# A change to a kernel

A Trainium2 kernel in raw Bass. Each change is traced through the code before it is run; then its result is given, and at the end why.

## The inputs

From the reference program:

~~~python
D_MODEL = 1024
BATCH = 1
SEQ = 512
DEPTH = 1
HEAD_DIM = 64
NSA_HEADS = 8
NSA_KV_HEADS = 2
NSA_GROUP = NSA_HEADS // NSA_KV_HEADS
SB_HEADS = 8
CMP_LEN = 32
CMP_STRIDE = 16
CMP_HIDDEN = 256
SEL_LEN = 64
SEL_TOPK = 4
WINDOW = 512
Q_BLOCK = 128
N_BUCKETS = 32
MAX_DISTANCE = 128
D_FF = 4 * D_MODEL
EPS = 1e-6
NEG = -1e30
FORCE_BONUS = 1e4
NSA_Q_W = NSA_HEADS * HEAD_DIM
NSA_KV_W = NSA_KV_HEADS * HEAD_DIM
SB_W = SB_HEADS * HEAD_DIM
SPLITS = (NSA_Q_W, 6 * NSA_KV_W, 3 * NSA_HEADS, 3 * SB_W, 2 * D_MODEL)
IN_COLS = sum(SPLITS)
kernel_name = 'hybrid_nsa_stickbreaking_block'
_drawn_inputs = setup_inputs
def setup_inputs(seed: int = 0) -> dict:
    key = jax.random.key(seed)
    ks = jax.random.split(key, 20)
    def nrm(k, shape, scale):
        return jax.random.normal(k, shape, jnp.float32) * scale
    flat_in = CMP_LEN * HEAD_DIM
    return {
        'x': nrm(ks[0], (BATCH, SEQ, D_MODEL), 1.0),
        'norm_attn': 1.0 + nrm(ks[1], (DEPTH, D_MODEL), 0.1),
        'w_in': nrm(ks[2], (DEPTH, D_MODEL, IN_COLS), D_MODEL ** -0.5),
        'rel_bias': nrm(ks[3], (N_BUCKETS, NSA_HEADS), 0.5),
        'cmp_k_pe': nrm(ks[4], (DEPTH, CMP_LEN, HEAD_DIM), 0.1),
        'cmp_k_w1': nrm(ks[5], (DEPTH, flat_in, CMP_HIDDEN), flat_in ** -0.5),
        'cmp_k_b1': nrm(ks[6], (DEPTH, CMP_HIDDEN), 0.02),
        'cmp_k_w2': nrm(ks[7], (DEPTH, CMP_HIDDEN, HEAD_DIM), CMP_HIDDEN ** -0.5),
        'cmp_v_pe': nrm(ks[8], (DEPTH, CMP_LEN, HEAD_DIM), 0.1),
        'cmp_v_w1': nrm(ks[9], (DEPTH, flat_in, CMP_HIDDEN), flat_in ** -0.5),
        'cmp_v_b1': nrm(ks[10], (DEPTH, CMP_HIDDEN), 0.02),
        'cmp_v_w2': nrm(ks[11], (DEPTH, CMP_HIDDEN, HEAD_DIM), CMP_HIDDEN ** -0.5),
        'w_up_nsa': nrm(ks[12], (DEPTH, NSA_Q_W, D_MODEL), NSA_Q_W ** -0.5),
        'w_up_sb': nrm(ks[13], (DEPTH, SB_W, D_MODEL), SB_W ** -0.5),
        'w_out': nrm(ks[14], (DEPTH, D_MODEL, D_MODEL), D_MODEL ** -0.5),
        'norm_mlp': 1.0 + nrm(ks[15], (DEPTH, D_MODEL), 0.1),
        'w_ff1': nrm(ks[16], (DEPTH, D_MODEL, D_FF), D_MODEL ** -0.5),
        'w_ff2': nrm(ks[17], (DEPTH, D_FF, D_MODEL), D_FF ** -0.5),
        'norm_final': 1.0 + nrm(ks[18], (D_MODEL,), 0.1),
    }
def setup_inputs(seed=0):
    import zlib
    import numpy as np
    out = dict(_drawn_inputs(seed))
    spreads = {}
    factors = {'cmp_k_pe': 24.838, 'cmp_k_b1': 64.0, 'cmp_v_pe': 3.828, 'cmp_v_b1': 8.0}
    for name, (base, spread) in spreads.items():
        noise = np.random.default_rng([zlib.crc32(name.encode()), seed]).standard_normal(out[name].shape)
        drawn = base * np.exp(spread * noise) if base else spread * noise
        out[name] = __import__('jax').numpy.asarray(drawn.astype(out[name].dtype))
    for name, factor in factors.items():
        out[name] = (out[name] * factor).astype(out[name].dtype)
    return out
~~~

## The kernel

This version passes the check below. Parts that the changes do not touch are left out, as marked.

~~~python
import math
from contextlib import ExitStack
import numpy as np
import concourse.bass as bass
from concourse import mybir
F32 = mybir.dt.float32
F32R = mybir.dt.float32r
BF16 = mybir.dt.bfloat16
U32 = mybir.dt.uint32
ALU = mybir.AluOpType
ACT = mybir.ActivationFunctionType
AX = mybir.AxisListType
P = 128
T = 512
D = 1024
KT = D // P
RT = T // P
# ... lines 18 to 20 left out
HG = H // G
PAIRS = 4
# ... lines 23 to 25 left out
CI = CL * DH // P
NB = T // 64
TOPK = 4
BUCKETS = 32
FT = 4 * D // P
# ... lines 31 to 36 stand in the diff
FORCE = 1e4
P_CK, P_CV, P_V, P_KS, P_KW, P_QN = 0, 1, 2, 4, 5, 6
P_SV, P_SQK, P_GM = 10, 14, 22
# ... lines 40 to 48 stand in the diff
GM_SB = 4
UNITS = PAIRS * 2 * G * RT
SB_BEFORE = [24, 8] + [12] * 6
SB_BEHIND = [12, 4] + [0] * 6
NS_AHEAD = 8
NS_LAST = 9
NS_PRODUCTS = [0, 0, 24 - NS_AHEAD] + [2, 4, 3, 4, 4, 4, 3, 4] * 7 + [2, 4, 3, 4, 4] + [8, 6, 4, 0, 0]
# ... lines 56 to 63 left out
def bank_plan():
    order = [(("pan", 0), 0), (("pan", 1), 1), (("v", 0), 2), (("v", 1), 3), ("rms", 6), ("vec0", 7), (("v", 2), 4),
# ... lines 66 to 79 left out
    order += [(("osb", p), 6) for p in range(PAIRS)]
    order += [(("gm", i), 6 if i > GM_SB and i % 2 == 0 else 7) for i in range(16)]
    order += [(("s", u), u % 3) for u in range(UNITS)]
    order += [(("t", u), 3 + u % 2) for u in range(UNITS)]
    order += [(("ons", p), 5) for p in range(PAIRS)]
    for n in range(KT):
# ... lines 86 to 93 stand in the diff
    for name, b in order:
        assert name not in use, name
        use[name] = (b, seen.get(b, 0))
        seen[b] = seen.get(b, 0) + 1
    return use
USE = bank_plan()
GATE_STEPS = gate_steps()
def panel_product(p):
    if P_V <= p < P_V + 2:
        return "v", RT - 1
    if P_SV <= p < P_SV + RING:
        return "pan", p - RING
    if p < P_GM:
        return "pan", p
    if p < P_UP:
        return "gm", p - P_GM
    if p < P_OUT:
# ... lines 111 to 128 stand in the diff
    return p, bg // G, bg % G, r, run
def block_kernel(nc, xT, panels, w_gn, norms, rel_bias, pe, w1, b1, w2, onehot, cst, outT):
    with ExitStack() as ctx:
        top = [nc.sbuf_base + (-nc.sbuf_base) % 64]
        fence = ctx.enter_context(nc.sbuf_tensor("arena", [P, (nc.sbuf_usable_end - top[0] - 256) // 4], F32))
        limit = nc.sbuf_usable_end
        def place(name, shape, dt=F32, at=None):
            size = int(np.prod(shape[1:])) * (2 if dt == BF16 else 4)
            size += (-size) % 64
            start = top[0] if at is None else at
            if at is None:
                top[0] += size
            assert start + size <= limit, (name, start + size - limit)
            return nc.alloc_sbuf_tensor_at(name, shape, dt, offset=start)
        def sem(name):
            return ctx.enter_context(nc.semaphore(name))
        whi = place("whi", [P, RING, 8, P], F32R)
        at_wlo = top[0]
        wlo = place("wlo", [P, RING, 8, P], F32R)
        wraw = [place(f"wraw{i}", [P, 8, P], at=at_wlo + 4096 * i) for i in range(RING)]
        rstd_b = place("rstd_b", [P, T])
        tmp_at = top[0]
        tmp = place("tmp", [P, 2, T])
        ones = place("ones", [P, P])
        nrm = place("nrm", [P, 3, KT])
        epsc = place("epsc", [P, 1])
        onec = place("onec", [P, 1])
        after_kept = top[0]
# ... lines 157 to 162 left out
        at_sbq = top[0]
# ... lines 164 to 167 left out
        at_sbv = top[0]
# ... lines 169 to 247 left out
        def with_suffix(name, at, at_sx):
            n = (at_sx - at) // 4
            t = place(name, [P, n + P], F32R, at=at)
            first = t[:, 2 * T:2 * T + P]
# ... lines 252 to 261 left out
        def probs_tile(run, r):
# ... lines 263 to 265 left out
            last = t[:, RT, P * r:P * r + P]
            return bass.AP(last.tensor, last.offset, [list(last.ap[0]), [-(T + P), r + 1], [1, P]])
        gm2 = place("gm2", [P, 16 - GM_IN_ATT, T], at=at_g)
        mx = [place(f"mx{i}", [P, T], at=at_sbk + 16384 + 2048 * i) for i in range(4)]
        x_res = place("x_res", [P, KT, T], at=at_sbk)
        h2h = place("h2h", [P, KT, T], F32R, at=at_q)
# ... lines 272 to 277 stand in the diff
        full = [sem(f"bank{i}_full") for i in range(8)]
        free = [sem(f"bank{i}_free") for i in range(8)]
        def where(name):
            return name if isinstance(name, list) else USE[name]
        def claim(eng, name):
            b, n = where(name)
            if not (isinstance(n, int) and n == 0):
                eng.wait_ge(free[b], n)
            return bank[b]
        def filled(ins, name):
            ins.then_inc(full[where(name)[0]], 1)
        def result(eng, name):
            b, n = where(name)
            eng.wait_ge(full[b], n + 1)
            return bank[b]
        def emptied(ins, name):
            ins.then_inc(free[where(name)[0]], 1)
        def stored(eng, name):
            b, n = where(name)
            eng.wait_ge(free[b], n + 1)
        x_in = [sem(f"x_in{i}") for i in range(KT)]
        small_in, table_in, cst_in, gn_in, cmp_in = sem("norms_in"), sem("bias_table_in"), sem("constants_in"), sem("gate_weights_in"), sem("cmp_weights_in")
        vec_out, dt_in, x2_in = sem("bias_out"), sem("bias_rows_in"), [sem("cmp_k_tokens_in"), sem("cmp_v_tokens_in")]
        hank_in, xres_in, out_sem = [sem(f"bias_in{i}") for i in range(PAIRS)], sem("residual_in"), sem("out_written")
        w_in = [sem(f"panel_in{i}") for i in range(RING)]
        sv_in = [sem(f"stick_value_panel_in{c}") for c in range(RING)]
        w_hi, w_lo, w_used = sem("panel_hi"), sem("panel_lo"), sem("panel_low_half_used")
        zero_done = sem("zero_halves")
        first_in, first_hi, first_lo = sem("first_half_panel_in"), sem("first_half_panel_hi"), sem("first_half_panel_lo")
        set_done, cast_done = sem("memsets"), sem("const_casts")
        h_hi, h_lo, sq_done, sqs_done = sem("h_hi"), sem("h_lo"), sem("sq_done"), sem("sqsum_done")
        rst, gn_split, gate_st = sem("rstd_ready"), sem("gate_weights_split"), sem("branch_gate_steps")
        t_in, t_hi = sem("scaled_in_bank"), sem("scaled_hi")
        bm_done, hid_act, kc_cp, kc_split = sem("block_matrices"), sem("hidden_gelu"), sem("kc_copied"), sem("kc_split")
        c_bias, c_min, c_sub, c_exp, c_pready, c_link = sem("cmp_bias"), sem("cmp_min"), sem("cmp_less_min"), sem("cmp_exp"), sem("cmp_probs"), sem("cmp_links")
        q_twice, k_twice = sem("stick_queries_twice"), sem("keys_twice")
        zc, ze, zl, zs = sem("z_clamped"), sem("z_exp"), sem("z_log"), sem("softplus")
        zh, zlo, c_acc = sem("softplus_hi"), sem("softplus_lo"), sem("stick_sums")
        o_hi, qm_done = sem("mixer_out_hi"), sem("masked_queries")
# ... lines 317 to 329 stand in the diff
        def stick_pv_done(eng, h):
            result(eng, ("osb", h // 2))
        def sparse_pv_done(eng, run):
            p, br = divmod(run // 2, 2)
            if br:
                result(eng, ("ons", p))
            else:
                eng.wait_ge(s_pv, p + 1)
        def token_pairs(eng, i):
            stored(eng, ("pan", i))
            for g in range(G):
                src = ckv[64 * g:64 * g + 64, i, :]
                eng.dma_start(x2[i][0:64, g, :], src).then_inc(x2_in[i], 16)
                eng.dma_start(x2[i][64:128, g, 0:T - 1], src[:, 1:T]).then_inc(x2_in[i], 16)
        def output(eng, t, n):
            eng.wait_ge(y_fin, KT * t + n + 1)
            eng.dma_start(outT[:, n, HALF[t]], x_res[:, n, HALF[t]]).then_inc(out_sem, 16)
        block = ctx.enter_context(nc.Block())
        @block.sync
        def _(sp):
            def panel(p, i=0):
                if p >= RING:
                    sp.wait_ge(w_used, p - RING + 1 + RING * i)
                sp.dma_start(wraw[p % RING][:], panels[p + RING * i].rearrange("p (k m) -> p k m", k=8)).then_inc(w_in[p % RING], 16)
            def panel_loop(first, last):
                rounds = (last - first) // RING
                with sp.Fori(0, rounds) as i:
                    for j in range(RING):
                        panel(first + j, i)
                for p in range(first + RING * rounds, last):
                    panel(p)
# ... lines 361 to 386 left out
            sp.dma_start(cstb[:], cst[:, 0:2 * P + 2 * T]).then_inc(cst_in, 16)
            sp.dma_start(tables[:], cst[:, 3 * P + 2 * T:]).then_inc(cst_in, 16)
# ... lines 389 to 392 left out
            for c in range(RING):
                sp.dma_start(svraw[c][:], panels[P_SV + c].rearrange("p (k m) -> p k m", k=8)).then_inc(sv_in[c], 16)
            for p in range(P_SQK, P_SQK + RING):
                sp.wait_ge(w_used, p - 2 * RING + 1)
                sp.dma_start(wraw[p % RING][:], panels[p].rearrange("p (k m) -> p k m", k=8)).then_inc(w_in[p % RING], 16)
            panel_loop(P_SQK + RING, P_GM + GM_SB + 4)
            for q in range(PAIRS):
                if q == 2:
                    panel(P_GM + GM_SB + 4)
                stick_pv_done(sp, H - 1 if q >= 2 else H - 3)
                sp.dma_start(hank[:, q], bass.AP(vf.tensor, 3 * P + 2 * T * q, [[1, P], [HG * 2 * T, G], [1, T]])).then_inc(hank_in[q], 16)
            panel_loop(P_GM + GM_SB + 5, P_UP + RING)
            sparse_pv_done(sp, 4 * PAIRS - 1)
# ... lines 406 to 412 stand in the diff
            sp.wait_ge(out_sem, 16 * 2 * KT)
# ... lines 414 to 420 stand in the diff
                ins.then_inc(w_lo, 1)
            for got, done, half in ((first_hi, first_lo, slice(0, 4)), (w_hi, w_lo, slice(4, 8))):
                pool.wait_ge(got, 1)
                nc.gpsimd.tensor_tensor(wlo[:, 0, half], wraw[0][:, half], whi[:, 0, half].bitcast(F32), ALU.subtract).then_inc(done, 1)
            for p in range(RING, P_SV):
                low(p)
            for c in range(RING):
                pool.wait_ge(w_hi, P_SV + c + 1)
# ... lines 429 to 439 stand in the diff
            A = nc.scalar.activation
            def exp_and_ln():
                nc.scalar.preload_act_table_set("natural_log_exp_and_others")
            exp_and_ln()
            act.dma_start(nrm[:], norms).then_inc(small_in, 16)
# ... lines 445 to 454 stand in the diff
                if half == 0:
                    act.wait_ge(w_in[s], landed(p))
                    result(act, panel_product(p - RING))
# ... lines 458 to 469 stand in the diff
            act.wait_ge(small_in, 16)
            for k in range(KT):
                if k == 3:
                    first_half(1, w_in[0], w_hi)
# ... lines 474 to 476 left out
                A(hh[:, k], xs[:, k], ACT.Copy, scale=nrm[:, 0, k:k + 1]).then_inc(h_hi, 1)
                if k == 0:
                    first_half(0, first_in, first_hi)
            for c in range(2):
                act.wait_ge(w_in[P_V + c], 16)
                A(vw_h[:, :, P * c:P * c + P], wraw[P_V + c][:], ACT.Copy).then_inc(w_hi, 1)
            act.wait_ge(gn_in, 16)
            A(vw_h[:, :, 2 * P:VW], gns[:], ACT.Copy).then_inc(gn_split, 1)
            for k in range(KT):
                if k >= 2:
                    act.wait_ge(sqs_done, k - 1)
                A(sqt[:, k % 2], xs[:, k], ACT.Square).then_inc(sq_done, 1)
# ... lines 489 to 588 left out
            for i in range(UNITS + 5):
# ... lines 590 to 608 left out
                if i >= 16 and i % 16 == 4:
                    p = i // 16 - 1
                    A(qn[0][:, p], result(act, ("ons", p))[:], ACT.Copy).then_inc(o_hi, 1)
# ... lines 612 to 618 left out
            for n in range(KT):
                act.wait_ge(mxs, n + 1)
                A(hh[:, n], mx[2 * (n % 2)][:], ACT.Copy).then_inc(m_hi, 1)
                split(P_UP + n + RING)
            for n in range(KT):
                stored(act, ("out", n))
                A(h2h[:, n], x_res[:, n], ACT.Copy, scale=nrm[:, 1, n:n + 1]).then_inc(h2hi, 1)
# ... lines 626 to 656 stand in the diff
            for t in range(2):
                c = HALF[t]
                for n in range(4):
                    stored(act, ("end", t, n))
                    act.wait_ge(y_ss, 4 * t + n + 3)
                    A(fin_sq[:, n % 2, c], x_res[:, 4 + n, c], ACT.Square).then_inc(y_sq, 1)
                ps = result(act, ("rms3", t))
                if t == 0:
                    act.wait_ge(r_lo, FT)
                emptied(A(tmp[:, 0, c], ps[:, c], ACT.Ln, bias=epsc[:], scale=1.0 / D), ("rms3", t))
                stored(act, ("rms3", t))
                A(tmp[:, 0, c], tmp[:, 0, c], ACT.Exp, scale=-0.5).then_inc(rs3, 1)
# ... lines 669 to 671 left out
        def _(dve):
# ... lines 673 to 719 left out
            for i in range(2):
                dve.wait_ge(x2_in[i], 16 * 4)
                for g in range(G):
                    src = x2[i][:, g, :]
                    row = src.ap[0]
# ... lines 725 to 793 left out
            def cmp_probs(r):
# ... lines 795 to 807 left out
                row = c_s[:].ap[0]
# ... lines 809 to 933 left out
            for n in range(KT):
# ... lines 935 to 944 left out
                V.tensor_tensor(a[:], a[:], b[:], ALU.add).then_inc(mxs, 1)
                dve.wait_ge(m_hi, n + 1)
                V.tensor_tensor(hl[:, n], a[:], hh[:, n].bitcast(F32), ALU.subtract).then_inc(m_lo, 1)
            dve.wait_ge(xres_in, 16 * RING)
            def add_sq(n, sq, acc, got, done):
# ... lines 950 to 952 left out
                else:
                    dve.wait_ge(done, n)
                    V.tensor_tensor(acc, acc, sq, ALU.add).then_inc(done, 1)
            for n in range(KT):
                ps = result(dve, ("out", n))
                ins = V.tensor_tensor(x_res[:, n], ps[:], x_res[:, n], ALU.add)
                emptied(ins, ("out", n))
                dve.wait_ge(h2hi, n + 1)
# ... lines 961 to 993 stand in the diff
                dve.wait_ge(rs3, t + 1)
                for n in range(KT):
                    V.scalar_tensor_tensor(out=x_res[:, n, c], in0=x_res[:, n, c], scalar=nrm[:, 2, n:n + 1], in1=tmp[:, 0, c],
                                           op0=ALU.mult, op1=ALU.mult).then_inc(y_fin, 1)
# ... lines 998 to 1001 left out
                    emptied(V.tensor_tensor(x_res[:, 4 + n, c], ps[:, c], x_res[:, 4 + n, c], ALU.add), ("end", t, n))
# ... lines 1003 to 1008 left out
        def _(pe_):
            M = nc.tensor.matmul
            def three(out, lh, ll, rh, rl, start, stop, **kw):
                M(out, ll, rh, start=start, stop=False, **kw)
# ... lines 1013 to 1019 stand in the diff
                        k, a = divmod(m, 3)
                    else:
                        a, k = divmod(m, KT)
                    if m == 0:
                        claim(pe_, name)
                    if m == 0 and p == 0:
                        pe_.wait_ge(first_lo, 1)
                    if m == (12 if p == 0 else 0):
                        pe_.wait_ge(w_lo, p + 1 + more)
                    if ready and a == 0:
# ... lines 1030 to 1036 stand in the diff
            def stick_values(r):
                pe_.wait_ge(w_lo, P_SV + RING)
                o = claim(pe_, ("sv", r))
                rows = slice(P * r, P * r + P)
                for k in range(KT):
# ... lines 1042 to 1044 left out
                    if r == RT - 1 and k >= KT - 2:
                        low.then_inc(w_used, 1)
                        mid.then_inc(w_used, 1)
# ... lines 1048 to 1052 left out
            def rounded(k):
                pe_.wait_ge([first_hi, w_hi][k // 4], 1)
# ... lines 1055 to 1195 left out
            def gate_products(first, count):
                while count:
# ... lines 1198 to 1200 left out
                    first, count = first + n, count - n
# ... lines 1202 to 1309 left out
            for i in range(0, UNITS + 5, 2):
# ... lines 1311 to 1313 left out
                products = sum(NS_PRODUCTS[i:i + 2])
# ... lines 1315 to 1324 left out
            with pe_.Fori(0, KT // RING) as i:
                for n in range(RING):
                    p = P_UP + n
                    s = p % RING
                    for m, (oh, ol) in enumerate((qn, (sq_h, sq_l))):
# ... lines 1330 to 1335 left out
                        if m == 1:
                            low.then_inc(w_used, 1)
# ... lines 1338 to 1351 left out
            for n in range(2):
                panel(P_FF + n, ("ff", 0, n), h2h, h2l, 21, 24, tilewise=True)
            b = claim(pe_, "rms2")
            pe_.wait_ge(x_ss, KT)
# ... lines 1356 to 1380 stand in the diff
            pe_.wait_ge(y_sq, 12)
            filled(M(bank[USE[("rms3", 1)][0]][:, HALF[1]], ones[:], fin_sq[:, 1, HALF[1]], start=False, stop=True), ("rms3", 1))
def bucket(n):
    exact = BUCKETS // 2
# ... lines 1385 to 1387 left out
def constants():
# ... lines 1389 to 1403 left out
    for r in range(2):
        own = (P * (r + 2) + np.arange(P)) // 64
        n = np.arange(NB)[None, :]
        add = np.where((n == own[:, None]) | (n == 0), FORCE, np.where(n <= own[:, None], 0.0, -FORCE))
# ... lines 1408 to 1411 left out
def kernel(**inputs):
# ... lines 1413 to 1415 left out
    w_in = a["w_in"][0]
    order = np.concatenate([np.arange(64) + 64 * h for j in range(PAIRS) for h in (j, j + HG)])
    kv = 512
    def cols(m):
# ... lines 1420 to 1427 left out
    ff1 = cols(a["w_ff1"][0])
    ff2 = [cols(a["w_ff2"][0][D * q:D * q + D]) for q in range(QF)]
    parts = [cols(kvc(0)), cols(kvc(1)), cols(kvc(3)), cols(kvc(5)), cols(kvc(2)), cols(kvc(4)),
             cols(w_in[:, 0:512][:, order]), cols(sb[:, 1024:1536])]
# ... lines 1432 to 1439 stand in the diff
    norms = np.stack([a["norm_attn"][0], a["norm_mlp"][0], a["norm_final"]]).reshape(3, KT, P).transpose(2, 0, 1)
    two = ("cmp_k", "cmp_v")
    pe = np.stack([a[c + "_pe"][0].reshape(CI, P) for c in two]).transpose(2, 0, 1)
    w1 = np.stack([a[c + "_w1"][0].reshape(CI, P, CM).transpose(1, 0, 2) for c in two])
# ... lines 1444 to 1451 left out
    args = [nc.dram_tensor(k, v.shape, mybir.dt.from_np(v.dtype), kind="ExternalInput").ap() for k, v in arrays.items()]
    args.append(nc.dram_tensor("out_0_dram", (P, KT, T), F32, kind="ExternalOutput").ap())
# ... lines 1454 to 1457 left out
~~~

## The check

Each version is built for the chip and then run in the instruction-level simulator with its race detector on. The run must end, and the outputs must be finite and agree with the reference within bounds. A version can fail by a data race, a semaphore race, a deadlock, NaN or inf, wrong values, a read of memory that it has not written, or a refusal by the build. The simulator fills memory that was never written with NaN and refuses most reads of bytes that still belong to an earlier tile. The race detector takes semaphore waits and drains, with what follows from them, as order. Queue order serves between TensorE's matmuls and transposes, except in the row-tile case below; on another engine it does not order a compute instruction's write after an earlier compute instruction's read, whatever the distance. It also counts as data races, when nothing orders them, two engines on one PSUM bank and 32-partition quadrant, reads included; two matmuls from different row tiles of one tiling mode into one bank and quadrant; and two Pool instructions in which different Q7 cores both read or both write the same 16 partitions, the cores being counted from each operand's start partition. A wait on an engine's compute instruction covers its earlier compute instructions. Most reads of SBUF or PSUM bytes last written under another tensor's name are refused, padding included.

## Change 1, to the kernel above

~~~diff
--- before.py
+++ after.py
@@ -31,6 +31,7 @@
 QF = 4
 EPS = 1e-6
 ALL = slice(0, P)
+ALL_T = slice(0, T)
 GROUP = [slice(0, DH), slice(DH, P)]
 HALF = [slice(0, T // 2), slice(T // 2, T)]
 BIG = 1e30
@@ -40,9 +41,11 @@
 P_UP = P_GM + 16
 P_OUT = P_UP + 8
 P_FF = P_OUT + 8
-FF_ORDER = [(1, 0), (1, 1), (2, 0), (1, 2), (2, 1), (1, 3), (2, 2), (2, 3)]
-NPANEL = P_FF + 8 * len(FF_ORDER)
 RING = 4
+P_FF2 = P_FF + 8
+N_PLAIN = P_FF2 + 32
+N_SEVEN = 4 * 3
+NPANEL = P_FF + 64
 X_EARLY = 6
 WARM = 9
 GM_IN_ATT = 12
@@ -86,8 +89,10 @@
         order += [(("up0", n), 2 * (n % 2)), (("up1", n), 2 * (n % 2) + 1)]
     order += [(("out", n), 4 + n % 2) for n in range(KT)]
     order += [("rms2", 6)]
-    for s, (which, q) in enumerate(FF_ORDER):
-        order += [(("ff", s, n), n % 4 if which == 1 else 4 + n % 2) for n in range(8 if s < 7 else 4)]
+    order += [(("ff", 0, n), n % 4) for n in range(8)]
+    for j in range(N_SEVEN):
+        order += [(("wa", j), j % 2), (("wx", j), 2), (("wr", j), 3), (("f2", 2 * j), 4), (("f2", 2 * j + 1), 5)]
+    order += [(("f2", 24 + n), 4 + n % 2) for n in range(4)]
     order += [(("end", t, n), 4 * t + n) for t in range(2) for n in range(4)]
     order += [(("rms3", t), t) for t in range(2)]
     seen, use = {}, {}
@@ -111,18 +116,44 @@
         return "up1", p - P_UP
     if p < P_FF:
         return "out", p - P_OUT
-    return "ff", (p - P_FF) // 8, (p - P_FF) % 8
+    if p < P_FF2:
+        return "ff", 0, p - P_FF
+    return "f2", p - P_FF2
+def slot(p):
+    if p < P_FF2:
+        return p % RING
+    m = p - P_FF2
+    return m % 2 if m < 2 * N_SEVEN else (2, 0, 1, 3)[m % 4]
+def source(p):
+    if p < P_FF2:
+        return p
+    m = p - P_FF2
+    return P_FF2 + 4 * (m // 2) + 2 + m % 2 if m < 2 * N_SEVEN else P_FF2 + 2 * N_SEVEN + m
+def in_slot_ahead_of(p):
+    if p < P_FF2:
+        return panel_product(p - RING)
+    m = p - P_FF2
+    if m < 2:
+        return "ff", 0, 6 + m
+    if m < 24:
+        return "f2", m - 2
+    return (("wx", N_SEVEN - 1), ("f2", 22), ("f2", 23), ("wr", N_SEVEN - 1))[m - 24] if m < 28 else ("f2", m - 4)
+def sum_slots():
+    s = [(0, 1, 2, 3)]
+    spare = 4
+    for j in range(1, N_SEVEN):
+        s1, s2, s3, s4 = s[-1]
+        s.append((spare, s3, s2, s1))
+        spare = s4
+    return s
+S1, S2, S3, S4 = range(4)
+SUM_SLOTS = sum_slots()
+T1, T3, T2, T4 = range(4)
 def later_use(name, i):
     b, use = USE[name]
     bi, per_i = USE[name[:-1] + (name[-1] + RING,)]
     assert b == bi
     return [b, use + (per_i - use) * i]
-def ff_use(stage, n, q, i):
-    b, use = USE[("ff", stage, n)]
-    bq, per_q = USE[("ff", stage + 2, n)]
-    bi, per_i = USE[("ff", stage, n + RING)]
-    assert b == bq == bi
-    return [b, use + (per_q - use) * q + (per_i - use) * i]
 def unit(u):
     run, r = divmod(u, RT)
     p, bg = divmod(run, 2 * G)
@@ -272,6 +303,24 @@
         h2l = place("h2l", [P, KT, T], F32R, at=at_q + 16384)
         r_h = place("r_h", [P, 2 * 8, T], F32R, at=at_sbv)
         r_l = place("r_l", [P, 2 * 8, T], F32R, at=at_sbv + 32768)
+        h2raw = place("h2raw", [P, KT, T], at=at_sbv + 49152)
+        th = place("th", [P, 4, 4, T // 2], F32R, at=after_kept)
+        tl = place("tl", [P, 4, 4, T // 2], F32R, at=after_kept + 16384)
+        sh = place("sh", [P, 4, 4, P], F32R, at=at_sbq + 4096)
+        land = place("land", [P, 8, P], at=at_sbq + 12288)
+        sl = place("sl", [P, 4, 4, P], F32R, at=at_sbv + 65536)
+        tr = place("tr", [P, 4, 4, T // 2], at=after_kept + 16384)
+        sr = place("sr", [P, 4, 4, P], at=at_sbv + 65536)
+        u2s = place("u2s", [P, T // 2], at=at_sbv + 73728)
+        def sum_hi(j, i):
+            c = SUM_SLOTS[j][i]
+            return sh[:, c] if c < 4 else whi[:, 3, 0:4]
+        def sum_raw(j, i):
+            c = SUM_SLOTS[j][i]
+            return sr[:, c] if c < 4 else wraw[3][:, 0:4]
+        def sum_lo(j, i):
+            c = SUM_SLOTS[j][i]
+            return sl[:, c] if c < 4 else wlo[:, 3, 0:4]
         fin_sq = place("fin_sq", [P, 2, T], at=after_kept)
         fin_ss = place("fin_ss", [P, T], at=after_kept + 4096)
         bank = [ctx.enter_context(nc.psum_tensor(f"bank{i}", [P, T], F32)) for i in range(8)]
@@ -317,13 +366,28 @@
         s_exp, s_rec, s_nrm, s_pv = sem("scores_exp"), sem("sum_reciprocal"), sem("probs_ready"), sem("sparse_pv")
         sig_done, mxs, m_hi, m_lo = sem("gates"), sem("mixed"), sem("mixed_hi"), sem("mixed_lo")
         x_sq, x_ss, h2hi, h2lo, rs2 = sem("x_squared"), sem("x_sqsum"), sem("h2_hi"), sem("h2_lo"), sem("rstd2_ready")
-        r_pos, r_sc, r_hi, r_lo = sem("relu"), sem("relu_squared"), sem("r_hi"), sem("r_lo")
+        r_sq, r_hi, r_lo = sem("relu_squared"), sem("r_hi"), sem("r_lo")
+        raw_h2, hx_raw, hx_hi, hx_lo = sem("h2_raw"), sem("h2_sums"), sem("h2_sums_hi"), sem("h2_sums_lo")
+        s_raw, s_hi, s_lo = sem("weight_sums"), sem("weight_sums_hi"), sem("weight_sums_lo")
+        pa_hi, pa_lo, pd_hi, pd_lo = sem("pair_first_hi"), sem("pair_first_lo"), sem("pair_second_hi"), sem("pair_second_lo")
+        s3_used, u2_ready, u2_copied, v_ready = sem("third_sum_used"), sem("u2_in_bank"), sem("u2_copied"), sem("v_in_bank")
+        c11_made, c22_made, pos2 = sem("c11_made"), sem("c22_made"), sem("second_tile_relu")
+        m7_copied, land_in = sem("m7_copied"), sem("pair_second_in")
         y_sq, y_ss, rs3, y_fin = sem("y_squared"), sem("y_sqsum"), sem("rstd3_ready"), sem("y_final")
         vf = nc.dram_tensor("bias_by_distance", [H, 2 * T], F32, kind="Internal").ap()
         def qm_steps(p):
             return 6 + (4 if p else 0) + 2 * p
         def landed(p):
-            return 16 * (p // RING + (1 if p < P_SV else 0))
+            if p < P_FF2:
+                return 16 * (p // RING + (1 if p < P_SV else 0))
+            m = p - P_FF2
+            if m < 2 * N_SEVEN:
+                return 16 * (source(p) // RING)
+            if slot(p) == 3:
+                return 16 * (P_FF2 // RING + (m - 24) // 4)
+            return 16 * ((P_FF2 + 4 * N_SEVEN + 4 * ((m - 24) // 4) + (0, 2, 3, 1)[m % 4]) // RING)
+        def landed_first(j):
+            return 16 * ((P_FF2 + 4 * j) // RING)
         def gate_tile(i):
             return gm[:, i, :] if i < GM_IN_ATT else gm2[:, i - GM_IN_ATT, :]
         SB_A = [(0, 0, T), (1, T, 2 * T), (2, 2 * T, SBW)]
@@ -406,7 +470,32 @@
             for n in range(RING):
                 sp.dma_start(x_res[:, 2 * n:2 * n + 2], xT[2 * n:2 * n + 2].rearrange("k p t -> p k t")).then_inc(xres_in, 16)
                 panel(P_UP + RING + n)
-            panel_loop(P_UP + 2 * RING, NPANEL)
+            panel_loop(P_UP + 2 * RING, P_FF2)
+            def late_panel(p):
+                sp.dma_start(wraw[slot(p)][:], panels[source(p)].rearrange("p (k m) -> p k m", k=8)).then_inc(w_in[slot(p)], 16)
+            def pair_panel(j, o, dst, landed):
+                sp.dma_start(dst[:], panels[P_FF2 + 4 * j + o].rearrange("p (k m) -> p k m", k=8)).then_inc(landed, 16)
+            for j in range(N_SEVEN):
+                if j == 0:
+                    sp.wait_ge(w_used, P_FF + 5)
+                else:
+                    result(sp, ("wx", j - 1))
+                pair_panel(j, 0, wraw[2], w_in[2])
+                if j:
+                    sp.wait_ge(pd_lo, j)
+                pair_panel(j, 1, land, land_in)
+                for o in range(2):
+                    sp.wait_ge(w_used, P_FF2 + 2 * j - 2 + o + 1)
+                    late_panel(P_FF2 + 2 * j + o)
+            for n in range(8):
+                m = 2 * N_SEVEN + n
+                if n == 0:
+                    result(sp, ("wx", N_SEVEN - 1))
+                elif n == 3:
+                    result(sp, ("wr", N_SEVEN - 1))
+                else:
+                    sp.wait_ge(w_used, P_FF2 + (m - 3 if n < 3 else m - 4) + 1)
+                late_panel(P_FF2 + m)
             for t in range(2):
                 for n in range(0, KT, t + 1):
                     output(sp, t, n)
@@ -414,7 +503,7 @@
         @block.gpsimd
         def _(pool):
             def low(p, i=0):
-                s = p % RING
+                s = slot(p)
                 pool.wait_ge(w_hi, p + 1 + RING * i)
                 for k in range(0, KT, 2):
                     ins = nc.gpsimd.tensor_tensor(wlo[:, s, k:k + 2], wraw[s][:, k:k + 2], whi[:, s, k:k + 2].bitcast(F32), ALU.subtract)
@@ -429,11 +518,11 @@
                 for k in range(0, KT, 2):
                     ins = nc.gpsimd.tensor_tensor(svw_l[:, c, k:k + 2], svraw[c][:, k:k + 2], svw_h[:, c, k:k + 2].bitcast(F32), ALU.subtract)
                 ins.then_inc(w_lo, 1)
-            rounds = (NPANEL - P_SQK) // RING
+            rounds = (P_FF2 - P_SQK) // RING
             with pool.Fori(0, rounds) as i:
                 for p in range(P_SQK, P_SQK + RING):
                     low(p, i)
-            for p in range(P_SQK + RING * rounds, NPANEL):
+            for p in range(P_SQK + RING * rounds, N_PLAIN):
                 low(p)
         @block.scalar
         def _(act):
@@ -445,10 +534,10 @@
             for k in (1, 2, 4, 6):
                 act.dma_start(xs[:, k, :], xT[k]).then_inc(x_in[k], 16)
             def split(p):
-                s = p % RING
+                s = slot(p)
                 act.wait_ge(w_in[s], landed(p))
                 if p >= RING:
-                    result(act, panel_product(p - RING))
+                    result(act, in_slot_ahead_of(p))
                 A(whi[:, s], wraw[s][:], ACT.Copy).then_inc(w_hi, 1)
             def split_half(p, half):
                 s = p % RING
@@ -458,12 +547,6 @@
                 ins = A(whi[:, s, 4 * half:4 * half + 4], wraw[s][:, 4 * half:4 * half + 4], ACT.Copy)
                 if half == 1:
                     ins.then_inc(w_hi, 1)
-            def split_next(stage, n, q, i):
-                p = P_FF + 8 * stage + n + RING
-                s = p % RING
-                act.wait_ge(w_in[s], landed(p) + 16 * (4 * q + i))
-                result(act, ff_use(stage, n, q, i))
-                A(whi[:, s], wraw[s][:], ACT.Copy).then_inc(w_hi, 1)
             def first_half(i, landed, done):
                 act.wait_ge(landed, 16)
                 A(whi[:, 0, 4 * i:4 * i + 4], wraw[0][:, 4 * i:4 * i + 4], ACT.Copy).then_inc(done, 1)
@@ -626,31 +709,75 @@
                 if n >= 2:
                     act.wait_ge(x_ss, n - 1)
                 A(tmp[:, n % 2], x_res[:, n], ACT.Square).then_inc(x_sq, 1)
+                A(h2raw[:, n], x_res[:, n], ACT.Copy, scale=nrm[:, 1, n:n + 1]).then_inc(raw_h2, 1)
                 split(P_OUT + n + RING)
+            for i in range(4):
+                act.wait_ge(hx_raw, i + 1)
+                A(th[:, i], tr[:, i], ACT.Copy).then_inc(hx_hi, 1)
             ps = result(act, "rms2")
             emptied(A(rstd_b[:], ps[:], ACT.Ln, bias=epsc[:], scale=1.0 / D), "rms2")
             stored(act, "rms2")
-            A(rstd_b[:], rstd_b[:], ACT.Exp, scale=-1.0).then_inc(rs2, 1)
-            def hidden_high(n, nr, row):
-                act.wait_ge(r_sc, nr + 1)
-                A(r_h[:, row], tmp[:, n % 2], ACT.Copy).then_inc(r_hi, 1)
+            A(rstd_b[:], rstd_b[:], ACT.Exp, scale=-0.5).then_inc(rs2, 1)
+            def hidden_high(nr):
+                q, n = divmod(nr, 8)
+                t = tmp[:, n % 2]
+                A(r_h[:, q % 2 * 8 + n], t, ACT.Square).then_inc(r_hi, 1)
+                A(t, t, ACT.Square).then_inc(r_sq, 1)
+            def pair_first_high(j):
+                act.wait_ge(w_in[2], landed_first(j))
+                result(act, ("wx", j - 1) if j else ("ff", 0, 4))
+                A(whi[:, 2], wraw[2][:], ACT.Copy).then_inc(pa_hi, 1)
+            def pair_second_high(j):
+                act.wait_ge(land_in, 16 * (j + 1))
+                result(act, ("wr", j - 1) if j else ("ff", 0, 5))
+                A(whi[:, 3, 4:8], land[:, 4:8], ACT.Copy).then_inc(pd_hi, 1)
+            def sum_high(j, i):
+                act.wait_ge(s_raw, 4 * j + i + 1)
+                A(sum_hi(j, i), sum_raw(j, i), ACT.Copy).then_inc(s_hi, 1)
             for n in range(8):
-                split(P_FF + n + RING)
-                hidden_high(n, n, n)
-            with act.Fori(0, QF - 1) as q:
-                b, use = USE[("ff", 2, 7)]
-                uses = USE[("ff", 4, 7)][1] - use
-                act.wait_ge(full[b], use - uses + 1 + uses * q)
-                with act.Fori(0, 2) as i:
-                    for n in range(RING):
-                        split_next(1, n, q, i)
-                        hidden_high(n, 8 + n + 8 * q + RING * i, (q + 1) % 2 * 8 + n + RING * i)
-                with act.Fori(0, 2) as i:
-                    for n in range(RING):
-                        split_next(2, n, q, i)
+                if n < 4:
+                    split(P_FF + n + RING)
+                stored(act, ("ff", 0, n))
+                hidden_high(n)
+                if n == 4:
+                    pair_first_high(0)
+                if n == 5:
+                    for i in range(4):
+                        sum_high(0, i)
+                if n >= 6:
+                    split(P_FF2 + n - 6)
+            for j in range(N_SEVEN):
+                if j:
+                    stored(act, ("wa", j - 1))
+                    hidden_high(8 + 2 * j - 2)
+                pair_second_high(j)
+                if j:
+                    act.wait_ge(pos2, j)
+                    hidden_high(8 + 2 * j - 1)
+                    stored(act, ("wr", j - 1))
+                act.wait_ge(r_lo, 8 + 2 * j - 1)
+                emptied(A(tmp[:, 0, 0:T // 2], result(act, ("wx", j))[:, 0:T // 2], ACT.Copy), ("wx", j))
+                act.wait_ge(s3_used, j + 1)
+                act.wait_ge(r_lo, 8 + 2 * j)
+                A(tmp[:, 1, T // 2:T], bank[3][:, 0:T // 2], ACT.Copy).then_inc(m7_copied, 1)
+                if j + 1 < N_SEVEN:
+                    pair_first_high(j + 1)
+                act.wait_ge(u2_ready, j + 1)
+                A(u2s[:], bank[j % 2][:, 0:T // 2], ACT.Copy).then_inc(u2_copied, 1)
+                split(P_FF2 + 2 * j + 2)
+                if j + 1 < N_SEVEN:
+                    for i in range(4):
+                        sum_high(j + 1, i)
+                split(P_FF2 + 2 * j + 3)
+            stored(act, ("wa", N_SEVEN - 1))
+            hidden_high(8 * QF - 2)
+            act.wait_ge(pos2, N_SEVEN)
+            hidden_high(8 * QF - 1)
+            split(P_FF2 + 26)
+            split(P_FF2 + 27)
             for n in range(4):
-                split(P_FF + 8 * 7 + n + RING)
-                stored(act, ("ff", 7, n))
+                split(P_FF2 + 28 + n)
+                stored(act, ("f2", 24 + n))
                 if n >= 2:
                     act.wait_ge(y_ss, n - 1)
                 A(fin_sq[:, n % 2], x_res[:, n], ACT.Square).then_inc(y_sq, 1)
@@ -961,33 +1088,122 @@
                 V.scalar_tensor_tensor(out=h2l[:, n], in0=x_res[:, n], scalar=nrm[:, 1, n:n + 1], in1=h2h[:, n].bitcast(F32),
                                        op0=ALU.mult, op1=ALU.subtract).then_inc(h2lo, 1)
                 add_sq(n, tmp[:, n % 2], mx[0][:], x_sq, x_ss)
+            near, far = slice(0, T // 2), slice(T // 2, T)
+            dve.wait_ge(raw_h2, KT)
+            V.tensor_tensor(tr[:, T1], h2raw[:, 0:4, far], h2raw[:, 0:4, near], ALU.subtract).then_inc(hx_raw, 1)
+            V.tensor_tensor(tr[:, T3], h2raw[:, 4:8, far], h2raw[:, 0:4, far], ALU.subtract).then_inc(hx_raw, 1)
+            dve.wait_ge(hx_raw, 1)
+            V.tensor_tensor(tr[:, T2], h2raw[:, 4:8, far], tr[:, T1], ALU.subtract).then_inc(hx_raw, 1)
+            dve.wait_ge(hx_raw, 3)
+            V.tensor_tensor(tr[:, T4], h2raw[:, 4:8, near], tr[:, T2], ALU.subtract).then_inc(hx_raw, 1)
+            for i in range(4):
+                if i == 2:
+                    dve.wait_ge(hx_raw, 4)
+                dve.wait_ge(hx_hi, i + 1)
+                V.tensor_tensor(tl[:, i], tr[:, i], th[:, i].bitcast(F32), ALU.subtract).then_inc(hx_lo, 1)
             dve.wait_ge(rs2, 1)
-            def hidden_tile(name, n, nr, row, peeled=False):
-                t = tmp[:, n % 2]
-                ps = result(dve, name)
-                if not (peeled and n < 2):
-                    dve.wait_ge(r_lo, nr - 1)
-                V.tensor_scalar(t, ps[:], 0.0, None, ALU.max).then_inc(r_pos, 1)
-                dve.wait_ge(r_pos, nr + 1)
-                emptied(V.tensor_tensor(t, ps[:], t, ALU.mult), name)
-                stored(dve, name)
-                V.tensor_tensor(t, t, rstd_b[:], ALU.mult).then_inc(r_sc, 1)
-                dve.wait_ge(r_hi, nr + 1)
-                V.tensor_tensor(r_l[:, row], t, r_h[:, row].bitcast(F32), ALU.subtract).then_inc(r_lo, 1)
+            def positive(out, src, cols):
+                return V.scalar_tensor_tensor(out=out, in0=src, scalar=0.0, in1=rstd_b[:, cols], op0=ALU.max, op1=ALU.mult)
+            def hidden_low(nr):
+                q, n = divmod(nr, 8)
+                row = q % 2 * 8 + n
+                dve.wait_ge(r_sq, nr + 1)
+                V.tensor_tensor(r_l[:, row], tmp[:, n % 2], r_h[:, row].bitcast(F32), ALU.subtract).then_inc(r_lo, 1)
             def add_product(name, n):
                 ps = result(dve, name)
                 emptied(V.tensor_tensor(x_res[:, n], ps[:], x_res[:, n], ALU.add), name)
+            def first_sums(j):
+                dve.wait_ge(land_in, 16 * (j + 1))
+                V.tensor_tensor(sum_raw(j, S1), land[:, 0:4], land[:, 4:8], ALU.add).then_inc(s_raw, 1)
+                dve.wait_ge(w_in[2], landed_first(j))
+                if j:
+                    dve.wait_ge(s3_used, j)
+                dve.wait_ge(s_raw, 4 * j + 1)
+                V.tensor_tensor(sum_raw(j, S2), sum_raw(j, S1), wraw[2][:, 0:4], ALU.subtract).then_inc(s_raw, 1)
+            def third_sum(j):
+                if j:
+                    dve.wait_ge(u2_ready, j)
+                V.tensor_tensor(sum_raw(j, S3), wraw[2][:, 0:4], land[:, 0:4], ALU.subtract).then_inc(s_raw, 1)
+            def fourth_sum(j):
+                if j:
+                    dve.wait_ge(v_ready, j)
+                dve.wait_ge(s_raw, 4 * j + 2)
+                V.tensor_tensor(sum_raw(j, S4), wraw[2][:, 4:8], sum_raw(j, S2), ALU.subtract).then_inc(s_raw, 1)
+            def sum_low(j, i):
+                dve.wait_ge(s_raw, 4 * j + 4)
+                dve.wait_ge(s_hi, 4 * j + i + 1)
+                V.tensor_tensor(sum_lo(j, i), sum_raw(j, i), sum_hi(j, i).bitcast(F32), ALU.subtract).then_inc(s_lo, 1)
+            def pair_first_low(j, half):
+                dve.wait_ge(s_raw, 4 * j + 3 + half)
+                dve.wait_ge(pa_hi, j + 1)
+                k = slice(4 * half, 4 * half + 4)
+                V.tensor_tensor(wlo[:, 2, k], wraw[2][:, k], whi[:, 2, k].bitcast(F32), ALU.subtract).then_inc(pa_lo, 1)
+            def pair_second_low(j):
+                dve.wait_ge(s_raw, 4 * j + 3)
+                dve.wait_ge(pd_hi, j + 1)
+                V.tensor_tensor(wlo[:, 3, 4:8], land[:, 4:8], whi[:, 3, 4:8].bitcast(F32), ALU.subtract).then_inc(pd_lo, 1)
+            def c11(j):
+                stored(dve, ("wx", j))
+                V.tensor_tensor(tmp[:, 0, near], bank[j % 2][:, near], tmp[:, 0, near], ALU.add).then_inc(c11_made, 1)
+                dve.wait_ge(c11_made, j + 1)
+                positive(tmp[:, 0, near], tmp[:, 0, near], near)
+            def c22(j):
+                dve.wait_ge(v_ready, j + 1)
+                dve.wait_ge(m7_copied, j + 1)
+                V.tensor_tensor(tmp[:, 1, far], bank[j % 2][:, near], tmp[:, 1, far], ALU.add).then_inc(c22_made, 1)
+            def c12(j):
+                a = result(dve, ("wa", j))
+                emptied(positive(tmp[:, 0, far], a[:, near], far), ("wa", j))
+            def c21(j):
+                r = result(dve, ("wr", j))
+                dve.wait_ge(u2_copied, j + 1)
+                emptied(V.tensor_tensor(tmp[:, 1, near], r[:, near], u2s[:], ALU.add), ("wr", j))
+                stored(dve, ("wr", j))
+                dve.wait_ge(c22_made, j + 1)
+                positive(tmp[:, 1], tmp[:, 1], ALL_T).then_inc(pos2, 1)
             for n in range(8):
-                hidden_tile(("ff", 0, n), n, n, n, peeled=True)
-            with dve.Fori(0, QF - 1) as q:
-                with dve.Fori(0, 2) as i:
-                    for n in range(RING):
-                        hidden_tile(ff_use(1, n, q, i), n, 8 + n + 8 * q + RING * i, (q + 1) % 2 * 8 + n + RING * i)
-                with dve.Fori(0, 2) as i:
-                    for n in range(RING):
-                        add_product(ff_use(2, n, q, i), n + RING * i)
+                ps = result(dve, ("ff", 0, n))
+                if n >= 2:
+                    dve.wait_ge(r_lo, n - 1)
+                emptied(positive(tmp[:, n % 2], ps[:], ALL_T), ("ff", 0, n))
+                hidden_low(n)
+                if n == 5:
+                    first_sums(0)
+                    third_sum(0)
+                    fourth_sum(0)
+                if n == 6:
+                    pair_first_low(0, 0)
+                    pair_first_low(0, 1)
+                    sum_low(0, S3)
+            for j in range(N_SEVEN):
+                if j:
+                    c12(j - 1)
+                    c21(j - 1)
+                    hidden_low(8 + 2 * j - 2)
+                sum_low(j, S2)
+                if j:
+                    hidden_low(8 + 2 * j - 1)
+                pair_second_low(j)
+                c11(j)
+                sum_low(j, S1)
+                sum_low(j, S4)
+                add_product(("f2", 2 * j), 2 * j % 8)
+                if j + 1 < N_SEVEN:
+                    first_sums(j + 1)
+                    third_sum(j + 1)
+                    pair_first_low(j + 1, 0)
+                c22(j)
+                if j + 1 < N_SEVEN:
+                    fourth_sum(j + 1)
+                    pair_first_low(j + 1, 1)
+                    sum_low(j + 1, S3)
+                add_product(("f2", 2 * j + 1), (2 * j + 1) % 8)
+            c12(N_SEVEN - 1)
+            c21(N_SEVEN - 1)
+            hidden_low(8 * QF - 2)
+            hidden_low(8 * QF - 1)
             for n in range(4):
-                add_product(("ff", 7, n), n)
+                add_product(("f2", 24 + n), n)
                 add_sq(n, fin_sq[:, n % 2], fin_ss[:], y_sq, y_ss)
             def final_norm(t):
                 c = HALF[t]
@@ -1013,7 +1229,7 @@
                 M(out, lh, rl, start=False, stop=False, **kw)
                 return M(out, lh, rh, start=False, stop=stop, **kw)
             def panel(p, name, xh, xl, first=0, last=24, ready=None, more=0, row=0, cols=slice(0, T), tilewise=False):
-                s = p % RING
+                s = slot(p)
                 b = bank[where(name)[0]]
                 for m in range(first, last):
                     if ready or tilewise:
@@ -1030,7 +1246,7 @@
                         pe_.wait_ge(ready, k + 1)
                     lhs = (wlo if a == 0 else whi)[:, s, k, :]
                     ins = M(b[:, cols], lhs, (xl if a == 1 else xh)[:, row + k, cols], start=(m == 0), stop=(m == 23))
-                    if a == 0 and k == KT - 1 and p < NPANEL - 4:
+                    if a == 0 and k == KT - 1 and p < N_PLAIN - 4:
                         ins.then_inc(w_used, 1)
                     if m == 23:
                         filled(ins, name)
@@ -1356,25 +1572,76 @@
             filled(M(b[:], ones[:], mx[0][:], start=True, stop=True), "rms2")
             for n in range(2, 8):
                 panel(P_FF + n, ("ff", 0, n), h2h, h2l)
-            with pe_.Fori(0, QF - 1) as q:
-                with pe_.Fori(0, 2) as i:
-                    for n in range(RING):
-                        panel(P_FF + 8 + n, ff_use(1, n, q, i), h2h, h2l, more=16 * q + RING * i)
-                with pe_.Fori(0, 2) as i:
-                    for n in range(RING):
-                        if n == 0:
-                            pe_.wait_ge(r_lo, 8 * q + 8)
-                        panel(P_FF + 16 + n, ff_use(2, n, q, i), r_h, r_l, more=16 * q + RING * i, row=q % 2 * 8)
-            pe_.wait_ge(r_lo, 8 * QF)
-            for n in range(4):
-                panel(P_FF + 56 + n, ("ff", 7, n), r_h, r_l, row=(QF - 1) % 2 * 8)
+            def products(o, wh, wl, xh, xl, start, stop):
+                for k in range(4):
+                    M(o, wl[:, k], xh[:, k], start=(start and k == 0), stop=False, skip_group_check=True)
+                for k in range(4):
+                    M(o, wh[:, k], xl[:, k], start=False, stop=False, skip_group_check=True)
+                for k in range(4):
+                    ins = M(o, wh[:, k], xh[:, k], start=False, stop=(stop and k == 3), skip_group_check=True)
+                return ins
+            def by_weight():
+                return [(a, k) for a in range(3) for k in range(KT)]
+            def last_rows_last():
+                return [(a, k) for a in range(3) for k in range(6)] + [(a, k) for k in (6, 7) for a in (0, 2, 1)]
+            def second_product(m, order, first=0, last=24):
+                p, name = P_FF2 + m, ("f2", m)
+                s, q = slot(p), m // 8
+                b = bank[where(name)[0]]
+                for i in range(first, last):
+                    a, k = order[i]
+                    if i == 0:
+                        claim(pe_, name)
+                        pe_.wait_ge(w_lo, p + 1)
+                    if m % 8 == 0 and k >= 6:
+                        if a == 1:
+                            pe_.wait_ge(r_lo, 8 * q + k + 1)
+                        else:
+                            pe_.wait_ge(r_hi, 8 * q + k + 1)
+                    elif i == 0 and m % 8 == 0:
+                        pe_.wait_ge(r_lo, 8 * q + 6)
+                    ins = M(b[:], (wlo if a == 0 else whi)[:, s, k, :], (r_l if a == 1 else r_h)[:, q % 2 * 8 + k], start=(i == 0), stop=(i == 23))
+                    if a == 0 and k == KT - 1:
+                        ins.then_inc(w_used, 1)
+                    if i == 23:
+                        filled(ins, name)
+            near, far = slice(0, T // 2), slice(T // 2, T)
+            pe_.wait_ge(hx_lo, 4)
+            for j in range(N_SEVEN):
+                a = claim(pe_, ("wa", j))[:, near]
+                pe_.wait_ge(pa_lo, 2 * j + 1)
+                products(a, whi[:, 2, 0:4], wlo[:, 2, 0:4], h2h[:, 0:4, near], h2l[:, 0:4, near], True, False)
+                x = claim(pe_, ("wx", j))[:, near]
+                pe_.wait_ge(pa_lo, 2 * j + 2)
+                filled(products(x, whi[:, 2, 4:8], wlo[:, 2, 4:8], h2h[:, 4:8, near], h2l[:, 4:8, near], True, True), ("wx", j))
+                r = claim(pe_, ("wr", j))[:, near]
+                pe_.wait_ge(s_lo, 4 * j + 1)
+                products(r, sum_hi(j, S3), sum_lo(j, S3), th[:, T3], tl[:, T3], True, False).then_inc(s3_used, 1)
+                second_product(2 * j, by_weight())
+                pe_.wait_ge(c11_made, j + 1)
+                pe_.wait_ge(s_lo, 4 * j + 2)
+                products(a, sum_hi(j, S2), sum_lo(j, S2), th[:, T2], tl[:, T2], False, False).then_inc(u2_ready, 1)
+                second_product(2 * j + 1, by_weight(), 0, 12)
+                pe_.wait_ge(u2_copied, j + 1)
+                pe_.wait_ge(s_lo, 4 * j + 3)
+                products(a, sum_hi(j, S1), sum_lo(j, S1), th[:, T1], tl[:, T1], False, False).then_inc(v_ready, 1)
+                second_product(2 * j + 1, by_weight(), 12, 24)
+                pe_.wait_ge(c22_made, j + 1)
+                pe_.wait_ge(s_lo, 4 * j + 4)
+                filled(products(a, sum_hi(j, S4), sum_lo(j, S4), h2h[:, 4:8, far], h2l[:, 4:8, far], False, True), ("wa", j))
+                pe_.wait_ge(m7_copied, j + 1)
+                pe_.wait_ge(pd_lo, j + 1)
+                filled(products(r, whi[:, 3, 4:8], wlo[:, 3, 4:8], th[:, T4], tl[:, T4], False, True), ("wr", j))
+            second_product(24, last_rows_last())
+            for m in range(25, 28):
+                second_product(m, by_weight())
             def total(t):
                 b = claim(pe_, ("rms3", t))
                 pe_.wait_ge(y_ss, 8 + 3 * t)
                 return M(b[:, HALF[t]], ones[:], fin_ss[:, HALF[t]], start=True, stop=(t == 0))
             for t in range(2):
                 for n in range(4):
-                    panel(NPANEL - 4 + n, ("end", t, n), r_h, r_l, row=(QF - 1) % 2 * 8, cols=HALF[t])
+                    panel(N_PLAIN - 4 + n, ("end", t, n), r_h, r_l, row=(QF - 1) % 2 * 8, cols=HALF[t])
                     if t == 1 and n == 0:
                         filled(total(0), ("rms3", 0))
             total(1)
@@ -1432,8 +1699,11 @@
     for p in range(PAIRS):
         parts += [cols(sb[:, P * p:P * p + P]), cols(sb[:, 512 + P * p:512 + P * p + P])]
     parts += [cols(gates), up, cols(a["w_out"][0])]
-    for which, q in FF_ORDER:
-        parts.append(ff1[8 * q:8 * q + 8] if which == 1 else ff2[q])
+    parts.append(ff1[0:8])
+    for j in range(N_SEVEN):
+        q, i = divmod(j, 4)
+        parts += [ff1[8 + 2 * j:10 + 2 * j], ff2[q][2 * i:2 * i + 2]]
+    parts.append(ff2[QF - 1])
     panels = np.concatenate(parts)
     assert panels.shape == (NPANEL, P, KT * P), panels.shape
     w_gn = w_in[:, 1280:1304].reshape(KT, P, 24).transpose(1, 0, 2)
~~~

### Trace

1. Hunks in diff order.
- Constants: `ALL_T`; `FF_ORDER` gives way to `P_FF2`=62, `N_PLAIN`=94, `N_SEVEN`=12, `NPANEL`=118.
- Bank plan: `wa` in banks 0/1, `wx` in 2, `wr` in 3, `f2` in 4/5.
- Helpers: `slot`, `source`, `in_slot_ahead_of`, `SUM_SLOTS`; `ff_use` removed.
- Tiles: `h2raw`, `th`, `tl`/`tr` (one address), `sh`, `land`, `sl`/`sr` (one address), `u2s`.
- Semaphores for the seven-product scheme; `landed`, `landed_first`.
- SP loads pair panels and late panels; Pool `low` runs to `N_PLAIN`.
- ACT: splits, `hidden_high` with two Square instructions, sum highs, bank copies.
- DVE: token sums, weight sums, lows, c11/c12/c21/c22, `add_product`.
- PE: `products`, `second_product`, the 12-trip loop.
- Host: panel order.

2. Algebra. A11=`wraw[2][0:4]`, A12=`wraw[2][4:8]`, A21=`land[0:4]`, A22=`land[4:8]`. S1=A21+A22, S2=S1-A11, S3=A11-A21, S4=A12-S2. T1=B12-B11, T3=B22-B12, T2=B22-T1, and `T4` is stored as B21-T2. Bank `wa` goes through M1, M1+M6, +M5, +S4·B22, which ends as C12. `wr` is M7 + A22(B21-T2), and C21 adds `u2s`. C11 is M1+M2, and C22 is `wa` after M5 plus M7. All four match Winograd's form. Exp with scale -0.5 gives rstd, so max times rstd, then Square, equals the old relu-squared over the variance. The values close.

3. Panel slots and counts. P_FF%4=2, so first-stage panels n=4,5,6,7 sit in slots 2,3,0,1. `f2` m=0,1 use slots 0,1 behind n=6,7, as `in_slot_ahead_of` states. m=0 has source 64, and `landed` gives 16*16. Slot 0 has had panels 0 to 60 in fours, 16 less the one in `sv_in`, so 15 loads, and this is the 16th. `landed_first(0)`=16*15 agrees with 14 earlier slot-2 loads. m=24: slot 2, 110//4=27 = 14+12+1. m=27: slot 3, 62//4=15 = 14+1. m=25: 112//4=28 = 15+12+1. The ACT splits run in index order 62..93, so Pool's `w_hi` p+1 holds. The SP wait for j=0, `P_FF2 - 2 + o + 1`, is 61 or 62, the uses of n=6 and n=7. Closed.

4. Sum slots. j=0 (0,1,2,3); j=1 (4,2,1,0); j=2 (3,1,2,4). S1(j+1) takes S4(j-1)'s slot, freed by `wa` j-1, which DVE met in `c12`. S2(j+1) takes S3(j)'s, behind `s3_used`. S3 takes S2's, behind `u2_ready`. S4 takes S1's, behind `v_ready`. Slot 4 is panel slot 3, last used by n=5, whose result DVE has taken. Closed.

5. Shared bytes `tr`/`tl`. `tl[:, 0]` overwrites T1, which T2 reads; `dve.wait_ge(hx_raw, 3)` covers that read. `tl[:, 2]` overwrites T2, which T4 reads; `hx_raw` 4 is awaited at i==2. ACT's reads are covered by `hx_hi`. `h2raw` lies on `r_l` rows 8 to 15; its reads end with `hx_raw` 4, before `hidden_low(8)`. The earlier tenants of these addresses are in lines left out. No finding.

6. Does DVE overwrite `wraw[2]` while its own sums read it? `pair_first_low(j, 0)` waits `s_raw` 4j+3 and half 1 waits 4j+4; these cover S2, S3 and S4. `sum_low` waits 4j+4, which covers S2's read of S1 and S4's read of S2. `land` is refilled only after `pd_lo`. Closed by those waits.

7. PSUM, trip j=0. PE writes M1 in bank 0, M2 in bank 2 and M7 in bank 3. ACT copies bank 2; `stored(dve, ("wx", j))` then lets DVE read bank 0, and PE waits `c11_made` before M6. ACT copies U2 after `u2_ready`, and PE waits `u2_copied` before M5. DVE reads in `c22` after `v_ready`, and PE waits `c22_made`. Bank 3 is copied after `s3_used`, and M4 waits `m7_copied`. No bank is shared at one time. Middle trip j=5 swaps `wa` to bank 1; trip 11 skips the j+1 work.

8. Deadlock? PE j=0 needs `pa_lo` 1 (DVE at n==6, after ACT's `pair_first_high(0)` at n==4) and `s_lo` 1 (S3, after four ACT sum highs at n==5, which need DVE's four sums at n==5). ACT then meets `s3_used`, loads behind `wx` 0, `u2_ready`, and the split of f2 2 behind f2 0. DVE's `first_sums(1)` precedes ACT's `sum_high(1, i)`, and `fourth_sum(1)` needs of the other engines only `v_ready` 1, which PE reaches with S1's low from DVE. In j=1 ACT waits `wa` 0 emptied, and DVE's `c12(0)` gives it. No cycle appears.

9. The hidden tile on ACT. The lines are `A(r_h[:, q % 2 * 8 + n], t, ACT.Square).then_inc(r_hi, 1)` and then `A(t, t, ACT.Square).then_inc(r_sq, 1)`, with `t = tmp[:, n % 2]`. The first reads all 512 columns of `t`, and the second writes the same bytes on every partition. Is there a wait between them? There is none: `r_hi` is incremented by the first, but ACT never waits on it; its waiters are on PE. The inputs of both are covered by `stored` or `pos2`, but those waits precede both instructions and say nothing of the first one's finish.

10. Does queue order settle step 9? The Trainium skill calls ScalarE's queue strict FIFO, and gives back-to-back ACTIVATEs an overlap of about 93 ns, so the second can start before the first has completed. The check states that on engines other than TensorE queue order does not order a write after an earlier read, whatever the distance. The second instruction reading `t` itself does not order its write against the other instruction's read. The removed code had a single ACT read of `tmp` per tile, and DVE's rewrite waited on `r_lo`. The pair in step 9 is therefore an unordered read and write of `tmp`. It occurs first at nr=0 and recurs through nr=31.

11. Remaining writers of `tmp`. ACT's copies into `tmp[:, 0, 0:T // 2]` and `tmp[:, 1, T // 2:T]` wait `r_lo` 8+2j-1 and 8+2j, which follow `r_sq` and so cover both Squares of the former tile. DVE's `positive` for n>=2 waits `r_lo` n-1. The second step of `c11` waits `c11_made`, and `c21`'s waits `c22_made` and `stored`. `u2s` is rewritten after `u2_ready` j+1, which follows `c11_made` j+1 and thus `c21(j)`. These close.

12. Operands and space: the new DVE and ACT operands are SBUF or one PSUM input each, and Pool touches SBUF only. Address overlap with unseen tiles cannot be formed from the printed lines.

13. Weighing: algebra, counts, slots, banks and progress all close. The one open place is the write-after-read on `tmp` inside `hidden_high`. It does not depend on schedule, since no semaphore path joins the two instructions, and it is met at the first hidden tile. The forecast is a data race reported on ACT at `A(t, t, ACT.Square)` against the preceding read of `t`.

Verdict before the run: it fails with a data race (chance of passing: 10 in 100).

### Result

The version passed the check. It also gave the right result on a Trainium2 chip.

## Why change 1 passed

A near version failed with a semaphore race:

~~~text
SemaphoreRace: SP (I-408) increments semaphore 142:panel_in3 from 224 to 240 and is not ordered after Activation (I-1748)'s wait for it >= 224, which can be met by SP (I-385) (incremented it to 224) and also by this update: on hardware the wait may pass after either.
~~~

From that version to this one:

~~~diff
--- before.py
+++ after.py
@@ -373,5 +373,5 @@
         s3_used, u2_ready, u2_copied, v_ready = sem("third_sum_used"), sem("u2_in_bank"), sem("u2_copied"), sem("v_in_bank")
         c11_made, c22_made, pos2 = sem("c11_made"), sem("c22_made"), sem("second_tile_relu")
-        m7_copied = sem("m7_copied")
+        m7_copied, land_in = sem("m7_copied"), sem("pair_second_in")
         y_sq, y_ss, rs3, y_fin = sem("y_squared"), sem("y_sqsum"), sem("rstd3_ready"), sem("y_final")
         vf = nc.dram_tensor("bias_by_distance", [H, 2 * T], F32, kind="Internal").ap()
@@ -384,7 +384,9 @@
             if m < 2 * N_SEVEN:
                 return 16 * (source(p) // RING)
+            if slot(p) == 3:
+                return 16 * (P_FF2 // RING + (m - 24) // 4)
             return 16 * ((P_FF2 + 4 * N_SEVEN + 4 * ((m - 24) // 4) + (0, 2, 3, 1)[m % 4]) // RING)
-        def landed_pair(j, o):
-            return 16 * ((P_FF2 + 4 * j + o) // RING)
+        def landed_first(j):
+            return 16 * ((P_FF2 + 4 * j) // RING)
         def gate_tile(i):
             return gm[:, i, :] if i < GM_IN_ATT else gm2[:, i - GM_IN_ATT, :]
@@ -472,6 +474,6 @@
             def late_panel(p):
                 sp.dma_start(wraw[slot(p)][:], panels[source(p)].rearrange("p (k m) -> p k m", k=8)).then_inc(w_in[slot(p)], 16)
-            def pair_panel(j, o, dst):
-                sp.dma_start(dst[:], panels[P_FF2 + 4 * j + o].rearrange("p (k m) -> p k m", k=8)).then_inc(w_in[2 + o], 16)
+            def pair_panel(j, o, dst, landed):
+                sp.dma_start(dst[:], panels[P_FF2 + 4 * j + o].rearrange("p (k m) -> p k m", k=8)).then_inc(landed, 16)
             for j in range(N_SEVEN):
                 if j == 0:
@@ -479,8 +481,8 @@
                 else:
                     result(sp, ("wx", j - 1))
-                pair_panel(j, 0, wraw[2])
+                pair_panel(j, 0, wraw[2], w_in[2])
                 if j:
                     sp.wait_ge(pd_lo, j)
-                pair_panel(j, 1, land)
+                pair_panel(j, 1, land, land_in)
                 for o in range(2):
                     sp.wait_ge(w_used, P_FF2 + 2 * j - 2 + o + 1)
@@ -723,9 +725,9 @@
                 A(t, t, ACT.Square).then_inc(r_sq, 1)
             def pair_first_high(j):
-                act.wait_ge(w_in[2], landed_pair(j, 0))
+                act.wait_ge(w_in[2], landed_first(j))
                 result(act, ("wx", j - 1) if j else ("ff", 0, 4))
                 A(whi[:, 2], wraw[2][:], ACT.Copy).then_inc(pa_hi, 1)
             def pair_second_high(j):
-                act.wait_ge(w_in[3], landed_pair(j, 1))
+                act.wait_ge(land_in, 16 * (j + 1))
                 result(act, ("wr", j - 1) if j else ("ff", 0, 5))
                 A(whi[:, 3, 4:8], land[:, 4:8], ACT.Copy).then_inc(pd_hi, 1)
@@ -1112,7 +1114,7 @@
                 emptied(V.tensor_tensor(x_res[:, n], ps[:], x_res[:, n], ALU.add), name)
             def first_sums(j):
-                dve.wait_ge(w_in[3], landed_pair(j, 1))
+                dve.wait_ge(land_in, 16 * (j + 1))
                 V.tensor_tensor(sum_raw(j, S1), land[:, 0:4], land[:, 4:8], ALU.add).then_inc(s_raw, 1)
-                dve.wait_ge(w_in[2], landed_pair(j, 0))
+                dve.wait_ge(w_in[2], landed_first(j))
                 if j:
                     dve.wait_ge(s3_used, j)
~~~

The easiest place to break was counting landings of panels in slot 3. In the near version the load into `land` raised `w_in[3]`, the semaphore that also reports loads into `wraw[3]`.

Panel 59 is first-stage n=5: `landed(59)` = 16*(59//4) = 224, awaited by ACT's `split(59)`. That wait is very likely I-1748, with I-385 loading panel 59 and I-408 loading the first `land`. Before that load SP waits only `w_used` at `P_FF + 5` = 59, which covers panels 0 to 58. Nothing says ACT has passed its wait for 224, or that panel 59's load has landed, so increments from either load can fill the count. The message states that rule; the Trainium skill's DMA page warns likewise of two DMAs in flight on one semaphore.

`m7_copied, land_in = sem("m7_copied"), sem("pair_second_in")` gives `land` its own count. ACT and DVE wait `16 * (j + 1)`, and the next load waits `pd_lo`, which follows both waits. Slot 3's own count then goes from 224 straight to 240 for m=27, hence `16 * (P_FF2 // RING + (m - 24) // 4)`. `w_in[2]` may stay shared: use of panel 58 follows its split, and later loads wait for `("wx", j - 1)` or, for m=28, for the use of m=24.

The trace in hindsight. Steps 10 and 13 were wrong as a forecast; what step 9 states of the lines and the waits is true. `A(t, t, ACT.Square)` after `A(r_h[:, q % 2 * 8 + n], t, ACT.Square)` has no wait between, as traced, yet no race was reported. Step 10 assumed that the second instruction's own read of the same `t` counts for nothing. Likely that in-place read stands for the earlier one; no message says so, and the check's wording on writes after reads reads otherwise. The Trainium skill calls the queue strict FIFO at one element per cycle; with identical patterns the second's write would trail the first's read, an inference.

The real risk was not visited. Step 3 checked the final values of `landed` but not whether each increment follows the preceding wait or the increments which that wait counts. Comparing `sp.wait_ge(w_used, P_FF + 5)` with `split(59)` shows why `land_in` is needed.

Step 11 mislabels one trip: `c11_made` j+1 follows `c21(j-1)`, not `c21(j)`; the order still holds.

To carry over. When a DMA load goes to a new buffer, check that its semaphore's earlier waits have passed, or that the increments they count have landed, before it is issued, not only that the final counts add up. Do not rank an in-place rewrite on ScalarE as a certain race with an earlier read when the rewriting instruction reads the same bytes in the same pattern as that read.
